# A change to a kernel

A Trainium2 kernel in raw Bass. Each change is traced through the code before it is run; then its result is given, and at the end why.

## The inputs

From the reference program:

~~~python
D_MODEL = 1024
BATCH = 1
SEQ = 256
DEPTH = 1
N_META = 16
N_HEADS = 16
N_KV_HEADS = 4
HEAD_DIM = 64
Q_PER_KV = N_HEADS // N_KV_HEADS
Q_DIM = N_HEADS * HEAD_DIM
KV_DIM = N_KV_HEADS * HEAD_DIM
WINDOW = 128
ATT_BLOCK = 128
N_BUCKETS = 32
MAX_DISTANCE = 128
SSM_EXPAND = 2
D_INNER = SSM_EXPAND * D_MODEL
SSM_HEAD_DIM = 64
N_SSM_HEADS = D_INNER // SSM_HEAD_DIM
N_GROUPS = 4
HEADS_PER_GROUP = N_SSM_HEADS // N_GROUPS
D_STATE = 128
CONV_WIDTH = 4
CONV_DIM = D_INNER + 2 * N_GROUPS * D_STATE
CHUNK = 128
DT_MIN = 0.001
DT_MAX = 0.1
N_EXPERTS = 32
TOP_K = 4
D_FF = D_MODEL
SWIGLU_ALPHA = 1.702
SWIGLU_LIMIT = 7.0
MOE_BLOCK = 256
N_BRANCHES = 2
EPS = 1e-5
IN_SIZES = (Q_DIM, KV_DIM, KV_DIM, D_INNER, CONV_DIM, N_SSM_HEADS, N_BRANCHES * D_MODEL)
IN_DIM = sum(IN_SIZES)
kernel_name = "hybrid_swa_ssd_moe_block"
_drawn_inputs = setup_inputs
def setup_inputs(seed: int = 0) -> dict:
    key = jax.random.key(seed)
    ks = jax.random.split(key, 24)
    def nrm(k, shape, scale):
        return jax.random.normal(k, shape, jnp.float32) * scale
    def gain(k, shape):
        return 1.0 + nrm(k, shape, 0.02)
    dt0 = jnp.exp(jax.random.uniform(ks[8], (DEPTH, N_SSM_HEADS), jnp.float32)
                  * (math.log(DT_MAX) - math.log(DT_MIN)) + math.log(DT_MIN))
    return {
        "x": nrm(ks[0], (BATCH, SEQ, D_MODEL), 1.0),
        "meta_tokens": nrm(ks[1], (N_META, D_MODEL), 1.0),
        "rel_bias": nrm(ks[2], (N_BUCKETS, N_HEADS), 0.5),
        "norm_mix_g": gain(ks[3], (DEPTH, D_MODEL)),
        "w_in": nrm(ks[4], (DEPTH, D_MODEL, IN_DIM), D_MODEL ** -0.5),
        "attn_sinks": nrm(ks[5], (DEPTH, N_HEADS), 0.5),
        "conv_w": nrm(ks[6], (DEPTH, CONV_WIDTH, CONV_DIM), CONV_WIDTH ** -0.5),
        "conv_b": nrm(ks[7], (DEPTH, CONV_DIM), 0.01),
        "dt_bias": dt0 + jnp.log(-jnp.expm1(-dt0)),
        "a_log": jnp.log(jax.random.uniform(ks[9], (DEPTH, N_SSM_HEADS), jnp.float32, 1.0, 16.0)),
        "d_skip": gain(ks[10], (DEPTH, N_SSM_HEADS)),
        "ssm_norm_g": gain(ks[11], (DEPTH, D_INNER)),
        "w_attn_br": nrm(ks[12], (DEPTH, Q_DIM, D_MODEL), Q_DIM ** -0.5),
        "w_ssm_br": nrm(ks[13], (DEPTH, D_INNER, D_MODEL), D_INNER ** -0.5),
        "w_out": nrm(ks[14], (DEPTH, D_MODEL, D_MODEL), D_MODEL ** -0.5),
        "norm_ffn_g": gain(ks[15], (DEPTH, D_MODEL)),
        "w_router": nrm(ks[16], (DEPTH, D_MODEL, N_EXPERTS), D_MODEL ** -0.5),
        "b_router": nrm(ks[17], (DEPTH, N_EXPERTS), 0.01),
        "w_exp_in": nrm(ks[18], (DEPTH, N_EXPERTS, D_MODEL, 2 * D_FF), D_MODEL ** -0.5),
        "b_exp_in": nrm(ks[19], (DEPTH, N_EXPERTS, 2 * D_FF), 0.01),
        "w_exp_out": nrm(ks[20], (DEPTH, N_EXPERTS, D_FF, D_MODEL), D_FF ** -0.5),
        "b_exp_out": nrm(ks[21], (DEPTH, N_EXPERTS, D_MODEL), 0.01),
        "norm_final_g": gain(ks[22], (D_MODEL,)),
    }
def setup_inputs(seed=0):
    import zlib
    import numpy as np
    out = dict(_drawn_inputs(seed))
    spreads = {}
    factors = {'attn_sinks': 8.0, 'b_exp_in': 8.0, 'b_exp_out': 8.0, 'norm_final_g': 2.83}
    for name, (base, spread) in spreads.items():
        noise = np.random.default_rng([zlib.crc32(name.encode()), seed]).standard_normal(out[name].shape)
        drawn = base * np.exp(spread * noise) if base else spread * noise
        out[name] = jnp.asarray(drawn.astype(out[name].dtype))
    for name, factor in factors.items():
        out[name] = (out[name] * factor).astype(out[name].dtype)
    return out
~~~

## The kernel

This version passes the check below. Parts that the changes do not touch are left out, as marked.

~~~python
import math
from contextlib import ExitStack
import numpy as np
import concourse.bass as bass
from concourse import mybir
F32 = mybir.dt.float32
BF16 = mybir.dt.bfloat16
U32 = mybir.dt.uint32
I32 = mybir.dt.int32
ALU = mybir.AluOpType
ACT = mybir.ActivationFunctionType
AX = mybir.AxisListType.X
P = 128
D = 1024
KT = D // P
META = 16
SEQ = 256
NT = META + SEQ
BLK = 128
HEADS, KV, HD = 16, 4, 64
NB, MAXD, WINDOW = 32, 128, 128
DI = 2048
SH = 32
# ... lines 24 to 27 left out
E = 32
FF = 1024
CAP = 64
PASSES = SEQ // CAP
EPS = 1e-5
# ... lines 33 to 39 left out
SLOTS = 12
SLOT = 2048
FSLOTS = 7
PARTS = 6
BUF = 2 * SLOT
NEG = -1e30
VL = 400
LK = NT + META + BLK
def distance_one_hots():
# ... lines 49 to 56 left out
    oh = np.zeros((NB + 1, 2, VL), np.float32)
# ... lines 58 to 61 left out
    def __init__(self, eng, sem, base=0):
        self.eng, self.sem, self.base, self.n = eng, sem, base, 0
    def link(self, ins):
        self.n += 1
        ins.then_inc(self.sem, 1)
        self.eng.wait_ge(self.sem, self.base + self.n)
def hybrid_layer(nc, x, meta, rel, g_mix, w_in, sinks, conv_w, conv_b, dt_bias, a_log, d_skip, g_ssm,
                 w_att, w_ssm, w_out, g_ffn, w_rt, b_rt, w1, b1, w2, b2, g_fin, c_sq, c_oh, out):
    ctx = ExitStack()
    with ctx:
        def sb(name, shape, dt=F32):
            return ctx.enter_context(nc.sbuf_tensor(name, shape, dt))
        def sem(name):
            return ctx.enter_context(nc.semaphore(name))
        ring = sb("ring", [P, SLOTS, SLOT])
        squares = sb("squares", [P, 5, P])
        ident, tri_le, tri_gt, ones, iota2 = (squares[:, i, :] for i in range(5))
        wdt = sb("wdt", [P, KT, SH])
        wrt = sb("wrt", [P, KT, E])
        rows = sb("rows", [P, 2, P])
        cols = sb("cols", [P, 152])
        col_cw, col_cb = cols[:, 0:96], cols[:, 96:120]
        col_gmix, col_gffn, col_gssm = cols[:, 120:128], cols[:, 128:136], cols[:, 136:152]
        dtb, alog, dskip, brt = (sb(n, [P, 32]) for n in ("dtb", "alog", "dskip", "brt"))
        sink_nat, sink_p = sb("sink_nat", [P, HEADS]), sb("sink_p", [P, HEADS])
        half_neg = sb("half_neg", [P, 8])
        ssq, rstd = sb("ssq", [P, 8]), sb("rstd", [P, 8])
        dts = sb("dts", [P, 7, 96])
# ... lines 90 to 94 left out
        def at(off, *shape, dt=F32):
            n = int(np.prod(shape))
            words = n if dt != BF16 else n // 2
            v = arena[:, off:off + words]
            if dt != F32:
                v = v.bitcast(dt)
            if len(shape) == 1:
                return v
            names = "abcd"[:len(shape)]
            return v.rearrange(f"p ({' '.join(names)}) -> p {' '.join(names)}",
                               **{names[i]: shape[i] for i in range(len(shape))})
# ... lines 106 to 110 left out
        R = 11520
# ... lines 112 to 137 left out
        sq_scratch = at(R + 12544, 512)
        yT = at(S0, 16, SEQ)
        mT = at(0, KT, SEQ)
# ... lines 141 to 158 stand in the diff
        SM = R + 13312
        gsel = at(SM, 2, CAP, dt=BF16)
        bsel = at(SM + 64, CAP, dt=BF16)
        pos = at(SM + 96, 2, 40)
        wtok = at(SM + 176, 2, 40)
        ident3 = at(SM + 256, 40)
        ofl = at(SM + 296, 8)
# ... lines 166 to 177 stand in the diff
        bias_rows = nc.dram_tensor("bias_rows", (HEADS, 2, VL), F32, kind="Internal").ap()
        slot_loaded = [sem(f"slot_loaded{i}") for i in range(SLOTS)]
        slot_used = sem("slot_used")
        even_loaded = [sem(f"even_loaded{i}") for i in range(PARTS)]
        odd_loaded = [sem(f"odd_loaded{i}") for i in DOUBLED]
        x_in, const_in, vec_in, row_in, rel_in = (sem(n) for n in ("x_in", "const_in", "vec_in", "row_in", "rel_in"))
        toep_out, toep_in, xres_in, b1_in, b1_spread, b2_in, gfin_in, out_done = (sem(n) for n in (
            "toep_out", "toep_in", "xres_in", "b1_in", "b1_spread", "b2_in", "gfin_in", "out_done"))
        dve_chain, act_chain = sem("dve_chain"), sem("act_chain")
        zeros_set, sq_done, ssq_ready, rstd_ready, un_ready, acc_final, tail_chain = (sem(n) for n in (
            "zeros_set", "sq_done", "ssq_ready", "rstd_ready", "un_ready", "acc_final", "tail_chain"))
        tile_ready, tile_saved = sem("tile_ready"), sem("tile_saved")
        rows_T, cols_saved, tab_ready, avec_ready, avec_saved = (sem(n) for n in (
            "rows_T", "cols_saved", "tab_ready", "avec_ready", "avec_saved"))
        a_ready, cum_ready, decay_ready, alog_exp, nabs_ready, dt_exp = (sem(n) for n in (
            "a_ready", "cum_ready", "decay_ready", "alog_exp", "nabs_ready", "dt_exp"))
        qk_ready, logit_done, max_ready, exp_ready, p_ready, pt_ready, ptm_saved, ptb_saved, pv_ready, ya_saved = (
            sem(n) for n in ("qk_ready", "logit_done", "max_ready", "exp_ready", "p_ready", "pt_ready",
                             "ptm_saved", "ptb_saved", "pv_ready", "ya_saved"))
        conv_ready, csig_ready, xs_ready, tr_ready, tr_saved, xdec0_ready, st0_ready, st0_saved, z_ready, z_saved = (
            sem(n) for n in ("conv_ready", "csig_ready", "xs_ready", "tr_ready", "tr_saved", "xdec0_ready",
                             "st0_ready", "st0_saved", "z_ready", "z_saved"))
        au_ready, seg_ready, e_ready, m_ready, y_ready, y_done, yn_ready = (sem(n) for n in (
# ... lines 201 to 209 stand in the diff
                             "esig_ready", "hs_ready", "hT_ready", "hT_saved"))
        b_ready, gw_ready, ye_saved, last_sc_ready, fin_ready = (sem(n) for n in (
            "b_ready", "gw_ready", "ye_saved", "last_sc_ready", "fin_ready"))
        def cols_of(w, c0, kt=KT, k0=0, n=256):
            return w[k0 * P:(k0 + kt) * P, c0:c0 + n].rearrange("(k p) c -> p k c", p=P)
        def slot_view(s, *shape):
            names = "abc"[:len(shape)]
            return ring[:, s, 0:int(np.prod(shape))].rearrange(
                f"p ({' '.join(names)}) -> p {' '.join(names)}", **{names[i]: shape[i] for i in range(len(shape))})
        chunks = []
        def add(*parts):
# ... lines 221 to 226 left out
        for j in range(2):
            for r in range(0, 4, 2):
                parts = []
# ... lines 230 to 241 left out
        def att_branch_chunk(dp):
            parts = []
# ... lines 244 to 247 left out
            return add(*parts)
        ca = [att_branch_chunk(dp) for dp in range(2)]
        cs = []
        for dp in range(4):
            if dp >= 2:
                ca.append(att_branch_chunk(dp))
# ... lines 254 to 265 stand in the diff
        T_X = 23
        T_Y = T_X + 24
        T_END = T_Y + 16
# ... lines 269 to 274 left out
        released = [None] * FRONT
        released[ck], released[cvv] = (tile_ready, T_K + 2), (tile_ready, T_V + 3)
        for i, n in enumerate(cq):
            released[n] = (tile_ready, T_Q[2 * i + 1] + 1)
        for i, n in enumerate(cx):
            released[n] = (tile_ready, T_X + 2 * i + 2)
        for i, pair in enumerate(cz):
            for n in pair:
                released[n] = (z_ready, 2 * i + 2)
        for dp in range(4):
            for n in cg[dp]:
# ... lines 286 to 293 stand in the diff
            return bank[4 if it else 7]
        GATE_FIRST = 5
        gate_before = [int(t in (1, 4, 6)) for t in range(8)]
# ... lines 297 to 302 left out
        def expert_arrived(eng, i, t, pair, odd):
            _, loaded = expert_buf(i, odd)
            eng.wait_ge(loaded, (pair if i in DOUBLED else t) * 16 + 16)
        w1_v = w1.rearrange("e (s p k) c -> e s p (k c)", p=P, k=2)
        w2_v = w2.rearrange("e (h p r) n -> e h p (r n)", p=P, r=4)
        def expert_sources(e, ahead=0):
            one = bass.ds(e, 1)
            src = [w1_v[ahead:][one, s].rearrange("e p f -> p (e f)") for s in range(4)]
            src += [w2_v[ahead:][one, h].rearrange("e p f -> p (e f)") for h in range(2)]
            return src
        G_PASS, EXP = E + 2, E + 1
        block = ctx.enter_context(nc.Block())
        @block.sync
        def _(sp):
            sp.dma_start(xin[:, 1:3, :], x.rearrange("(c p) d -> p c d", p=P)).then_inc(x_in, 16)
            sp.dma_start(xin[0:META, 0, :], meta).then_inc(x_in, 16)
            sp.wait_ge(row_in, 5 * 16)
            def fetch(i, src, odd):
                dst, loaded = expert_buf(i, odd)
                if i >= 4:
                    dst = dst.rearrange("p (c f) -> p c f", c=2)
                sp.dma_start(dst, src).then_inc(loaded, 16)
            sources = expert_sources(0), expert_sources(1)
            for n, parts in enumerate(chunks):
                if n == ca[0] + FSLOTS + 1:
                    sp.wait_ge(y_done, 8)
                    for i in range(2):
                        fetch(i, sources[0][i], 0)
# ... lines 331 to 351 stand in the diff
                    fetch(i, sources[i], odd)
            def single(sources, odd, used):
                for i in range(DOUBLED.stop, PARTS):
                    sp.wait_ge(slot_used, used + (i + 1))
                    fetch(i, sources[i], odd)
            def step(e, odd, used):
                sources, following = expert_sources(e), expert_sources(e, 1)
                doubled(following, 1 - odd, used)
                single(sources, odd, used)
            def last_two(used):
                single(expert_sources(E - 2), 0, used)
                sources = expert_sources(E - 1)
# ... lines 364 to 374 left out
            with sp.If(more):
# ... lines 376 to 383 left out
                sp.wait_ge(slot_used, PASSES * E * PARTS - PARTS + 1)
            sp.wait_ge(slot_used, E * PARTS - PARTS + 1)
            sp.dma_start(gfin, bass.AP(g_fin.tensor, 0, [[0, P], [1, D]])).then_inc(gfin_in, 16)
            for c in range(2):
                sp.wait_ge(fin_ready, c + 1)
                sp.dma_start(out[c * P:(c + 1) * P, :], fin[:, c, :]).then_inc(out_done, 16)
            sp.wait_ge(out_done, 32)
        @block.gpsimd
# ... lines 392 to 398 stand in the diff
                pool.tensor_tensor(rstd[:, a:b], ssq[:, a:b], half_neg[:, a:b],
                                   ALU.pow).then_inc(rstd_ready, 1)
            rsqrt(0)
            for dst, src, n in ((dtb, dt_bias, SH), (alog, a_log, SH), (dskip, d_skip, SH), (brt, b_rt, E),
                                (sink_nat, sinks, HEADS)):
                pool.dma_start(dst[:, :], bass.AP(src.tensor, 0, [[0, P], [1, n]])).then_inc(vec_in, 16)
            pool.dma_start(wdt[:, :, :], cols_of(w_in, COL_DT, n=SH)).then_inc(vec_in, 16)
            pool.dma_start(wrt[:, :, :].rearrange("p (s k) e -> p s k e", k=2), w_rt.rearrange("(s p k) e -> p s k e", p=P, k=2)).then_inc(vec_in, 16)
# ... lines 407 to 412 left out
            with nc.allow_non_contiguous_dma(reason="short runs of the bias"):
                pool.dma_start(toep[:, :, 0:META], toeplitz(0, 0, META)).then_inc(toep_in, 16)
                pool.dma_start(toep[:, :, META:NT], toeplitz(META, 1, SEQ)).then_inc(toep_in, 16)
                pool.dma_start(toep[:, :, NT:NT + META], toeplitz(BLK, 0, META)).then_inc(toep_in, 16)
                pool.dma_start(toep[:, :, NT + META:LK], toeplitz(BLK + META, 1, BLK)).then_inc(toep_in, 16)
            for n in range(1, 7):
                rsqrt(n)
                if n == 2:
                    pool.wait_ge(y_done, 8)
                    pool.dma_start(xres, x.rearrange("(c p) d -> p c d", p=P)).then_inc(xres_in, 16)
                    pool.wait_ge(tile_ready, T_END)
                    pool.dma_start(b1raw[0:E, :], b1).then_inc(b1_in, 16)
# ... lines 425 to 432 stand in the diff
                        pool.dma_start(ysb[CAP * half:CAP * half + E, :], b2[:, 512 * half:512 * half + 512]).then_inc(b2_in, 16)
        @block.scalar
        def _(act):
# ... lines 436 to 438 left out
            act.dma_start(rows[0:96, 0, :], conv_w.rearrange("w (i c) -> (w i) c", c=P)).then_inc(row_in, 16)
            act.dma_start(rows[96:120, 0, :], conv_b.rearrange("(i c) -> i c", c=P)).then_inc(row_in, 16)
            act.dma_start(rows[0:8, 1, :], g_mix.rearrange("(i c) -> i c", c=P)).then_inc(row_in, 16)
            act.dma_start(gffn4[0:4, :], g_ffn.rearrange("(s c) -> s c", s=4)).then_inc(row_in, 16)
            act.dma_start(rows[8:24, 1, :], g_ssm.rearrange("(i c) -> i c", c=P)).then_inc(row_in, 16)
            def squared(ins, val):
                ins.then_inc(sq_done, 1)
                act.wait_ge(sq_done, val)
            act.wait_ge(x_in, 32)
            act.wait_ge(zeros_set, 1)
            for c, r in ((0, META), (1, P), (2, P)):
                squared(sc.activation(uT.rearrange("p k n -> p (k n)")[0:r, 0:D], xin[0:r, c, :], ACT.Square,
                                      accum_out=ssq[0:r, c:c + 1]), c + 1)
# ... lines 452 to 464 left out
            def saved(ins):
# ... lines 466 to 488 left out
            def att_exp(t):
                act.wait_ge(max_ready, t + 1)
                for half in range(2):
                    for n, (a, b) in enumerate(((0, NT), (NT, LK))):
                        ch.link(sc.activation(logit[:, t % 2, half, a:b], logit[:, t % 2, half, a:b], ACT.Exp,
                                              bias=stats[:, 1, 2 * half + n:2 * half + n + 1],
                                              accum_out=stats[:, 3, 2 * half + n:2 * half + n + 1]))
# ... lines 496 to 582 left out
            for it in range(8):
# ... lines 584 to 588 left out
                squared(sc.activation(sq_scratch, zy[:, c, 512 * g:512 * g + 512], ACT.Square,
                                      accum_out=ssq[:, it:it + 1]), 3 + it + 1)
            for i in range(16):
# ... lines 592 to 616 stand in the diff
            def expert(t):
                for half in range(2):
                    act.wait_ge(glu_ready, t * 2 + half + 1)
                    sc.activation(sig[:, half, :], glu[:, half, :], ACT.Sigmoid, scale=ALPHA).then_inc(esig_ready, 1)
                s2_save(t + 1)
                for half in range(2):
                    act.wait_ge(hT_ready, t * 2 + half + 1)
                    sc.activation(hT[:, half, :, :], bank[4 + half][:, 0:256].rearrange("p (b n) -> p b n", b=2),
                                  ACT.Copy).then_inc(hT_saved, 1)
                act.wait_ge(slot_used, t * PARTS + PARTS)
                sc.activation(ysb, bank[6][:, :], ACT.Copy).then_inc(ye_saved, 1)
            act.wait_ge(s2_ready, 1)
            sc.activation(s2[:, 0:P], bank[6][:, 0:P], ACT.Copy).then_inc(ye_saved, 1)
            sc.activation(s2[:, P:SEQ], bank[6][:, P:SEQ], ACT.Copy).then_inc(s2_saved, 1)
# ... lines 631 to 635 left out
                with act.Fori(E, PASSES * E) as t:
                    expert(t)
# ... lines 638 to 644 stand in the diff
            ch = Chain(dve, dve_chain)
            def done(ins, s, val):
                ins.then_inc(s, 1)
                dve.wait_ge(s, val)
            ch.link(v.memset(half_neg[:, :], -0.5))
            ch.link(v.memset(ssq[:, :], 1.0))
# ... lines 651 to 808 left out
            def ssd_post(it):
# ... lines 810 to 815 left out
                for i in range(2):
                    for j in range(2):
                        src = bank[2 + j][:, :].rearrange("p (q i o d) -> p q i o d", q=2, i=2, o=2)[:, :, i, i, :]
# ... lines 819 to 831 left out
            for it in range(8):
# ... lines 833 to 838 left out
                    group_scale(0)
                if it == 5:
# ... lines 841 to 846 stand in the diff
                    dve.wait_ge(b1_in, 16)
                    ch.link(v.tensor_copy(b1all[0:E, :], b1raw[0:E, :]))
                    ch.link(v.tensor_tensor(b1raw[0:E, :], b1raw[0:E, :], b1all[0:E, :], ALU.subtract))
                    ch.link(v.tensor_copy(b1mid[0:E, :], b1raw[0:E, :]))
                    ch.link(v.tensor_tensor(b1raw[0:E, :], b1raw[0:E, :], b1mid[0:E, :], ALU.subtract))
                    done(v.tensor_copy(b1lo[0:E, :], b1raw[0:E, :]), b1_ready, 1)
# ... lines 853 to 912 stand in the diff
                ins.then_inc(g_ready, 1)
            def bias_row(col):
                v.tensor_copy(bsel[0:3 * E, :], ident3[0:3 * E, bass.ds(col, 1)].to_broadcast([3 * E, CAP])).then_inc(b_ready, 1)
# ... lines 916 to 921 left out
            def usel_save(n):
                dve.wait_ge(gat_ready, n + 1)
                v.tensor_tensor(usel, bank[7][:, :].rearrange("p (k s) -> p k s", k=KT),
                                col_gffn.unsqueeze(2).to_broadcast([P, KT, CAP]), ALU.mult).then_inc(usel_ready, 1)
            def expert(t, e, b):
                for half in range(2):
# ... lines 928 to 932 left out
                    done(v.tensor_scalar(glu[:, half, :], hv[:, :, 0], LIMIT, None, ALU.min), glu_ready, t * 2 + half + 1)
                    ch.link(v.tensor_scalar(lin[:, half, :], hv[:, :, 1], -LIMIT, LIMIT, ALU.max, ALU.min))
                    ch.link(v.scalar_tensor_tensor(lin[:, half, :], lin[:, half, :], 1.0, glu[:, half, :], ALU.add, ALU.mult))
                    dve.wait_ge(esig_ready, t * 2 + half + 1)
                    v.tensor_tensor(hsw[:, half, :], lin[:, half, :], sig[:, half, :], ALU.mult).then_inc(hs_ready, 1)
                usel_save(t + b + 1)
# ... lines 939 to 946 stand in the diff
                    w2x = gwt.rearrange("p c (h s) -> p c h s", h=2)[:, :, :, 0:E]
# ... lines 948 to 954 stand in the diff
            first_of_pass(None)
            base = ch.n
# ... lines 957 to 962 left out
            with dve.If(more):
                after = ch.n
                EXTRA = 1
                with dve.Fori(0, PASSES - 1) as b:
                    ch.base, ch.n = b * (EXTRA + E * PER) + after, 0
                    dve.wait_ge(gw_ready, b * EXP + (EXP + 1))
# ... lines 969 to 975 left out
                        expert(b * E + e + E, e, b + 1)
            tail = Chain(dve, tail_chain)
# ... lines 978 to 984 stand in the diff
                for n in range(2):
                    ins = v.scalar_tensor_tensor(fin[:, c, 512 * n:512 * n + 512], bank[2 * c + n][:, :], rstd[:, 4 + c:5 + c],
# ... lines 987 to 989 left out
        def _(pe):
            tn = nc.tensor
            def mm(o, lhsT, rhs, first, last):
                return tn.matmul(o, lhsT, rhs, start=first, stop=last, skip_group_check=True)
# ... lines 994 to 1117 left out
            def conv_transposes(i):
# ... lines 1119 to 1124 left out
                src = bT[:, i, :] if i < 4 else xs[:, i % 3, :]
# ... lines 1126 to 1216 left out
            for i in range(16):
# ... lines 1218 to 1221 left out
                for c in range(2):
                    ins = tn.transpose(b[:, P * c:P * c + P], zy[:, c, P * i:P * i + P], ident)
                ready(ins)
                if i in (3, 7):
                    branch(1, (i // 4,))
            for j in range(2, 12):
# ... lines 1228 to 1276 stand in the diff
                    for part in range(3):
                        for c in range(2):
                            ins = mm(bank[7][:, CAP * k:CAP * k + CAP], upart[:, part, c, P * k:P * k + P],
                                     gsel[:, c, :], part == 0 and c == 0, part == 2 and c == 1)
                ins.then_inc(gat_ready, 1)
# ... lines 1282 to 1294 left out
            def expert(t, b, pair, odd):
# ... lines 1296 to 1300 left out
                pe.wait_ge(usel_ready, t + b + 1)
                for i in range(4):
                    expert_arrived(pe, i, t, pair, odd)
                    w = expert_buf(i, odd)[0].rearrange("p (k h m c r) -> p k h m c r", k=2, h=2, c=2, r=4)
                    for half in range(2):
                        for kk in range(2):
                            k = 2 * i + kk
                            for c in range(2):
                                ins = mm(bank[4 + half][64 * c:64 * c + 64, :], usel[:, k, :], w[:, kk, half, :, c, :],
                                         False, k == KT - 1)
                        if i == 3 and half == 0:
                            ins.then_inc(hid_ready, 1)
# ... lines 1313 to 1318 stand in the diff
                    pe.wait_ge(hs_ready, t * 2 + half + 1)
                    for q in range(2):
                        ins = tn.transpose(bank[4 + half][:, P * q:P * q + P], hsw[:, half, q::2], ident)
                    ins.then_inc(hT_ready, 1)
                pe.wait_ge(s2_saved, t + 2)
                for half in range(2):
# ... lines 1325 to 1327 left out
                    for c in range(2):
                        for q in range(2):
                            for n in range(2):
                                ins = mm(bank[6][64 * n:64 * n + 64, :], hT[:, half, q, 64 * c:64 * c + 64],
# ... lines 1332 to 1340 stand in the diff
                for odd in range(2):
                    expert(pair * 2 + odd, 0, pair, odd)
            more = pe.value_load(ofl[0:1, 0:1].bitcast(I32), min_val=0, max_val=1)
            with pe.If(more):
                with pe.Fori(0, PASSES - 1) as b:
                    gather(b * G_PASS + G_PASS)
# ... lines 1347 to 1385 left out
~~~

## The check

Each version is built for the chip and then run in the instruction-level simulator with its race detector on. The run must end, and the outputs must be finite and agree with the reference within bounds. A version can fail by a data race, a semaphore race, a deadlock, NaN or inf, wrong values, a read of memory that it has not written, or a refusal by the build. The simulator fills memory that was never written with NaN and refuses most reads of bytes that still belong to an earlier tile.

## Change 1, to the kernel above

~~~diff
--- before.py
+++ after.py
@@ -141,18 +141,20 @@
         gsig = ring[:, SLOTS - 2:SLOTS, :].rearrange("p s (a b) -> p (s a) b", b=512)
         gmul = at(R + 12288, 2, 512)
         gffn4 = at(2176, 256)
-        acc = xres = ures = at(4224, 2, D)
-        un = at(R + 4096, 2, D)
-        u2T = at(2176, KT, SEQ)
+        acc = xres = at(4224, 2, D)
+        squared_out = at(R + 4096, 512)
+        u2T = at(R + 12288, KT, P)
         upart = at(R + 10240, 3, 2, D, dt=BF16)
         b1raw = at(R + 10240, 2 * FF)
         b1all = at(10496, 2 * FF, dt=BF16)
         b1mid, b1lo = at(R + 4096, 2 * FF, dt=BF16), at(R + 5120, 2 * FF, dt=BF16)
-        ysb = at(4224, 512)
-        rt = at(4736, 16, 64)
-        glu, sig = at(4736, 2, 256), at(5248, 2, 256)
-        s2 = at(5760, SEQ)
-        gwt = at(6016, 2, P)
+        ysb, glu = at(R + 12288, 512), at(R + 12800, 2, 256)
+        sig = at(4224, 2, 256)
+        s2 = wdt[:, :, :].rearrange("p k h -> p (k h)")
+        gwt = rows[:, :, :]
+        router_words = dts[:, :, :].rearrange("p a b -> p (a b)")
+        lg, mk, left, off, expl = (router_words[:, 64 * i:64 * i + 64].rearrange("p (c e) -> p c e", c=2) for i in range(5))
+        gsel0 = router_words[:, 320:448].rearrange("p (c n) -> p c n", c=2)
         usel = at(R + 4096, KT, CAP)
         hT = at(R + 4608, 2, 2, P)
         lin = hsw = at(R + 5120, 2, 256)
@@ -166,12 +168,10 @@
         maskb = at(SM + 304, 2, E, dt=BF16)
         tri_lt_b, ones_b = at(SM + 336, P, dt=BF16), at(SM + 400, P, dt=BF16)
         topv, negm, wsum = at(SM + 464, 2, 8), at(SM + 480, 2, 1), at(SM + 484, 2, 1)
-        topi = at(SM + 488, 2, 8).bitcast(U32)
-        topf, tope = at(SM + 504, 2, 8), at(SM + 520, 2, 8)
         def ring_pair(j):
             return ring[:, 2 * j:2 * j + 2, :].rearrange("p s w -> p (s w)")
         even_bufs = [at(6400, BUF), ring_pair(4), at(R, BUF), at(R + 6144, BUF), ring_pair(1), ring_pair(5)]
-        odd_bufs = [ring_pair(0), ring_pair(2), ring_pair(3), at(0, BUF)]
+        odd_bufs = [ring_pair(3), ring_pair(2), ring_pair(0), at(0, BUF)]
         DOUBLED = range(len(odd_bufs))
         gfin, fin = odd_bufs[0][:, 0:D], odd_bufs[0][:, D:3 * D].rearrange("p (c d) -> p c d", c=2)
         bank = [ctx.enter_context(nc.psum_tensor(f"bank{i}", [P, 512], F32)) for i in range(8)]
@@ -201,9 +201,10 @@
             "au_ready", "seg_ready", "e_ready", "m_ready", "y_ready", "y_done", "yn_ready"))
         gate_ready, gate_saved, branch_used, gsig_ready, m_done, h_ready, h_done = (sem(n) for n in (
             "gate_ready", "gate_saved", "branch_used", "gsig_ready", "m_done", "h_ready", "h_done"))
-        u2_ready, u2_saved, lg_ready, b2_cleared, topexp_in, topexp_ready, mask_ready, rank_ready, up_done, resid_done = (
-            sem(n) for n in ("u2_ready", "u2_saved", "lg_ready", "b2_cleared", "topexp_in", "topexp_ready", "mask_ready", "rank_ready", "up_done", "resid_done",
-                             ))
+        u2_ready, u2_saved, u2_last_saved, lg_ready, b2_cleared, topexp_in, topexp_ready, mask_ready, rank_ready, u_ready = (
+            sem(n) for n in ("u2_ready", "u2_saved", "u2_last_saved", "lg_ready", "b2_cleared", "topexp_in", "topexp_ready",
+                             "mask_ready", "rank_ready", "u_ready"))
+        wo_half, gat_half = sem("wo_half"), sem("gat_half")
         b1_ready, flag_ready, hid_ready = sem("b1_ready"), sem("flag_ready"), sem("hid_ready")
         g_ready, gat_ready, s2_ready, s2_saved, usel_ready, glu_ready, esig_ready, hs_ready, hT_ready, hT_saved = (
             sem(n) for n in ("g_ready", "gat_ready", "s2_ready", "s2_saved", "usel_ready", "glu_ready",
@@ -254,12 +255,15 @@
             cs.append([add((K8, cols_of(w_ssm, 256 * dp, k0=k0))) for k0 in (0, 8)])
         co = [add((lambda s: slot_view(s, 2, 1024), cols_of(w_out, 0, kt=2, k0=2 * i, n=1024))) for i in range(4)]
         FRONT = len(chunks)
-        loaded_at, seen = [], [0] * SLOTS
+        slot_of = [n % FSLOTS for n in range(FRONT - 4)] + [4, 5, 0, 1]
+        loaded_at, seen, before, held = [], [0] * SLOTS, [], [None] * SLOTS
         for n, parts in enumerate(chunks):
-            seen[n % FSLOTS] += 16 * len(parts)
-            loaded_at.append(seen[n % FSLOTS])
+            seen[slot_of[n]] += 16 * len(parts)
+            loaded_at.append(seen[slot_of[n]])
+            before.append(held[slot_of[n]])
+            held[slot_of[n]] = n
         def arrived(eng, n):
-            eng.wait_ge(slot_loaded[n % FSLOTS], loaded_at[n])
+            eng.wait_ge(slot_loaded[slot_of[n]], loaded_at[n])
         T_U, T_K, T_V = 0, 8, 10
         T_DT, T_DTT = 17, 19
         T_Q = [13, 14, 15, 16, 18, 20, 21, 22]
@@ -286,8 +290,6 @@
                 released[n] = (gate_ready, 2 * dp + 2)
             for bi, n in enumerate((ca[dp], *cs[dp])):
                 released[n] = (branch_used, branch_order.index((dp, bi)) + 1)
-        for n in co:
-            released[n] = (h_ready, 2)
         def z_bank(it):
             return bank[5 if it else 3]
         def cb_bank(it):
@@ -331,21 +333,24 @@
                 if n == co[0]:
                     sp.wait_ge(tile_ready, T_END)
                     fetch(2, sources[0][2], 0)
+                if n == co[2]:
+                    sp.wait_ge(*released[held[FSLOTS - 1]])
+                    fetch(0, sources[1][0], 1)
                 if n >= FSLOTS:
-                    sp.wait_ge(*released[n - FSLOTS])
+                    sp.wait_ge(*released[before[n]])
                 for dst, src in parts:
-                    sp.dma_start(dst(n % FSLOTS), src).then_inc(slot_loaded[n % FSLOTS], 16)
+                    sp.dma_start(dst(slot_of[n]), src).then_inc(slot_loaded[slot_of[n]], 16)
             def first_experts():
                 sp.wait_ge(branch_used, 12)
                 fetch(3, sources[0][3], 0)
                 fetch(4, sources[0][4], 0)
                 sp.wait_ge(m_done, 8)
                 fetch(5, sources[0][5], 0)
-                sp.wait_ge(h_ready, 2)
-                for i in range(3):
+                sp.wait_ge(wo_half, 1)
+                fetch(1, sources[1][1], 1)
+                sp.wait_ge(h_ready, 3)
+                for i in range(2, 4):
                     fetch(i, sources[1][i], 1)
-                sp.wait_ge(lg_ready, 1)
-                fetch(3, sources[1][3], 1)
             def doubled(sources, odd, used):
                 for i in DOUBLED:
                     sp.wait_ge(slot_used, used + (i + 1))
@@ -392,7 +397,7 @@
         def _(pool):
             pool.dma_start(ohs[0:NB + 1, :, :], c_oh).then_inc(rel_in, 16)
             pool.dma_start(tab[0:NB, 0, :], rel).then_inc(rel_in, 16)
-            norms = ((0, 3), (0, 4), (4, 8), (0, 1), (1, 2), (4, 5), (5, 6))
+            norms = ((0, 3), (0, 4), (4, 8), (4, 5), (5, 6), (4, 5), (5, 6))
             def rsqrt(n):
                 pool.wait_ge(ssq_ready, n + 1)
                 a, b = norms[n]
@@ -425,8 +430,8 @@
                     pool.wait_ge(b1_ready, 1)
                     pool.dma_start(b1all[E:2 * E, :], b1mid[0:E, :]).then_inc(b1_spread, 16)
                     pool.dma_start(b1all[2 * E:3 * E, :], b1lo[0:E, :]).then_inc(b1_spread, 16)
-                if n == 3:
-                    pool.wait_ge(up_done, 1)
+                if n == 4:
+                    pool.wait_ge(lg_ready, 2)
                     pool.memset(ysb, 0.0).then_inc(b2_cleared, 1)
                     pool.wait_ge(b2_cleared, 1)
                     for half in range(2):
@@ -592,25 +597,36 @@
                 act.wait_ge(tile_ready, T_Y + i + 1)
                 saved(sc.activation(yT[:, i, :], bank[4 + i % 4][:, 0:SEQ], ACT.Copy,
                                     scale=col_gssm[:, i:i + 1]))
-            for c in range(2):
-                act.wait_ge(h_done, 2 * c + 2)
-                act.wait_ge(b1_spread, 32)
-                squared(sc.activation(un[:, c, :], acc[:, c, :], ACT.Square, accum_out=ssq[:, c:c + 1]), 11 + c + 1)
-                for k in range(KT):
-                    if k % 4 == 0:
-                        act.wait_ge(u2_ready, 2 * c + k // 4 + 1)
-                    ins = sc.activation(u2T[:, k, P * c:P * c + P], bank[4 + 2 * c + k // 4][:, P * (k % 4):P * (k % 4) + P],
+            def h_square(c, n):
+                act.wait_ge(h_ready, 1 if c == 0 else 2 + n)
+                squared(sc.activation(squared_out, bank[2 * c + n][:, :], ACT.Square,
+                                      accum_out=ssq[:, 2 * c + n:2 * c + n + 1]), 11 + 2 * c + n + 1)
+            def u2_save(group, c, ks):
+                act.wait_ge(u2_ready, group)
+                for k in ks:
+                    ins = sc.activation(u2T[:, k, :], bank[4 + 2 * c + k // 4][:, P * (k % 4):P * (k % 4) + P],
                                         ACT.Copy, scale=col_gffn[:, k:k + 1])
-                    if k % 4 == 3:
-                        ins.then_inc(u2_saved, 1)
+                ins.then_inc(u2_saved, 1)
+            def u_norm(c):
+                act.wait_ge(u2_ready, 2 if c == 0 else 5)
+                act.wait_ge(rstd_ready, 4 + c)
+                sc.activation(acc[:, c, :], acc[:, c, :], ACT.Copy, scale=rstd[:, 4 + c:5 + c]).then_inc(u_ready, 1)
+            act.wait_ge(b1_spread, 32)
+            h_square(0, 0)
+            h_square(0, 1)
+            u2_save(1, 0, range(4))
+            u2_save(2, 0, range(4, 8))
+            h_square(1, 0)
+            u_norm(0)
+            act.wait_ge(lg_ready, 1)
+            u2_save(3, 1, range(4))
+            h_square(1, 1)
+            u2_save(4, 1, (4, 5))
+            u_norm(1)
             act.wait_ge(topexp_in, 1)
             for c in range(2):
-                ins = sc.activation(tope[:, c, 0:4], topv[:, c, 0:4], ACT.Exp, bias=negm[:, c, :],
-                                    accum_out=wsum[:, c, :])
-                if c:
-                    ins.then_inc(topexp_ready, 1)
-                else:
-                    ch.link(ins)
+                ins = sc.activation(expl[:, c, :], lg[:, c, :], ACT.Exp, bias=negm[:, c, :])
+            ins.then_inc(topexp_ready, 1)
             def s2_save(n):
                 act.wait_ge(s2_ready, n + 1)
                 sc.activation(s2, bank[6][:, 0:SEQ], ACT.Copy).then_inc(s2_saved, 1)
@@ -638,7 +654,7 @@
             for i in range(4):
                 act.wait_ge(last_sc_ready, i + 1)
                 squared(sc.activation(glu.rearrange("p a b -> p (a b)"), bank[i][:, :], ACT.Square,
-                                      accum_out=ssq[:, i:i + 1]), 13 + i + 1)
+                                      accum_out=ssq[:, i:i + 1]), 15 + i + 1)
         @block.vector
         def _(dve):
             v = nc.vector
@@ -841,6 +857,13 @@
                     group_norm(0)
             group_scale(1)
             group_norm(1)
+            ch.link(v.tensor_tensor(tri_lt_b, tri_le, ident, ALU.subtract))
+            ch.link(v.tensor_copy(ones_b, ones))
+            ch.link(v.memset(pos, -1.0))
+            ch.link(v.memset(wtok, 0.0))
+            ch.link(v.memset(ident3, 0.0))
+            for i in range(3):
+                ch.link(v.tensor_copy(ident3[E * i:E * i + E, 0:E], ident[E * i:E * i + E, E * i:E * i + E]))
             dve.wait_ge(gsig_ready, 8)
             for d in range(8):
                 if d == 6:
@@ -853,60 +876,52 @@
                 dve.wait_ge(branch_used, branch_done(d // 2))
                 ch.link(v.tensor_tensor(gmul[:, d % 2, :], gsig[:, d, :], bank[d % 4][:, :], ALU.mult))
                 done(v.tensor_tensor(mT[:, d, :], gmul[:, d % 2, 0:256], gmul[:, d % 2, 256:512], ALU.add), m_done, d + 1)
-            dve.wait_ge(xres_in, 16)
+            def h_save(c, s0, s1, count):
+                n = s0 // 2
+                done(v.tensor_copy(acc[:, c, :].rearrange("p (s k q) -> p s q k", s=4, k=2)[:, s0:s1, :, :],
+                                   bank[2 * c + n][:, 256 * (s0 % 2):256 * (s0 % 2) + 256 * (s1 - s0)].rearrange(
+                                       "p (s q k) -> p s q k", s=s1 - s0, k=2)), h_done, count)
+            def h_scale(c):
+                dve.wait_ge(sq_done, 11 + 2 * c + 2)
+                ch.link(v.tensor_tensor(ssq[:, 4 + c:5 + c], ssq[:, 2 * c:2 * c + 1], ssq[:, 2 * c + 1:2 * c + 2], ALU.add))
+                done(v.tensor_scalar(ssq[:, 4 + c:5 + c], ssq[:, 4 + c:5 + c], 1.0 / D, EPS, ALU.mult, ALU.add), ssq_ready, 4 + c)
+            def choose(c):
+                dve.wait_ge(lg_ready, c + 1)
+                dve.wait_ge(rstd_ready, 4 + c)
+                ch.link(v.scalar_tensor_tensor(lg[:, c, :], bank[4][:, E * c:E * c + E], rstd[:, 4 + c:5 + c], brt[:, :],
+                                               ALU.mult, ALU.add))
+                ch.link(v.max(topv[:, c, :], lg[:, c, :]))
+                ch.link(v.tensor_scalar(negm[:, c, :], topv[:, c, 0:1], -1.0, None, ALU.mult))
+                ch.link(v.memset(topv[:, c, 4:8], 3e38))
+                ch.link(v.match_replace(left[:, c, :], topv[:, c, :], lg[:, c, :], -3e38))
+                done(v.tensor_tensor(maskb[:, c, :], lg[:, c, :], left[:, c, :], ALU.not_equal), mask_ready, c + 1)
+                ch.link(v.tensor_tensor(mk[:, c, :], lg[:, c, :], left[:, c, :], ALU.not_equal))
+            dve.wait_ge(h_ready, 1)
+            h_save(0, 0, 2, 1)
+            h_save(0, 2, 4, 2)
+            h_scale(0)
+            dve.wait_ge(h_ready, 2)
+            h_save(1, 0, 2, 3)
+            dve.wait_ge(h_ready, 3)
+            h_save(1, 2, 3, 4)
+            h_save(1, 3, 4, 5)
+            h_scale(1)
+            dve.wait_ge(u2_ready, 5)
+            v.tensor_tensor(u2T[:, 6:8, :], bank[7][:, 256:512].rearrange("p (k n) -> p k n", k=2),
+                            col_gffn[:, 6:8].unsqueeze(2).to_broadcast([P, 2, P]), ALU.mult).then_inc(u2_last_saved, 1)
+            choose(0)
+            choose(1)
+            done(v.tensor_scalar(off, mk, -1000.0, 1000.0, ALU.mult, ALU.add), topexp_in, 1)
+            dve.wait_ge(rank_ready, 1)
+            ch.link(v.tensor_tensor(pos[:, :, 0:E], bank[5][:, 0:64].rearrange("p (c e) -> p c e", c=2), off, ALU.add))
             for c in range(2):
-                dve.wait_ge(h_ready, c + 1)
-                for n in range(2):
-                    done(v.tensor_tensor(acc[:, c, 512 * n:512 * n + 512], bank[2 * c + n][:, :],
-                                         xres[:, c, 512 * n:512 * n + 512], ALU.add), h_done, 2 * c + n + 1)
-                dve.wait_ge(sq_done, 12 + c)
-                done(v.tensor_scalar(ssq[:, c:c + 1], ssq[:, c:c + 1], 1.0 / D, EPS, ALU.mult, ALU.add), ssq_ready, 4 + c)
-                dve.wait_ge(rstd_ready, 4 + c)
-                dve.wait_ge(b1_spread, 32)
-                done(v.tensor_scalar(un[:, c, :].rearrange("p (s k q) -> p s q k", s=4, k=2),
-                                     acc[:, c, :].rearrange("p (s q k) -> p s q k", s=4, k=2),
-                                     rstd[:, c:c + 1], None, ALU.mult), un_ready, 4 + c)
-                ch.link(v.tensor_copy(upart[:, 0, c, :], un[:, c, :]))
-                dve.wait_ge(resid_done, c + 1)
-                ch.link(v.tensor_tensor(ures[:, c, :], un[:, c, :], upart[:, 0, c, :], ALU.subtract))
-                ch.link(v.tensor_copy(upart[:, 1, c, :], ures[:, c, :]))
-                ch.link(v.tensor_tensor(ures[:, c, :], ures[:, c, :], upart[:, 1, c, :], ALU.subtract))
-                done(v.tensor_copy(upart[:, 2, c, :], ures[:, c, :]), up_done, c + 1)
-            ch.link(v.tensor_tensor(tri_lt_b, tri_le, ident, ALU.subtract))
-            ch.link(v.tensor_copy(ones_b, ones))
-            ch.link(v.memset(pos, -1.0))
-            ch.link(v.memset(wtok, 0.0))
-            ch.link(v.memset(ident3, 0.0))
-            for i in range(3):
-                ch.link(v.tensor_copy(ident3[E * i:E * i + E, 0:E], ident[E * i:E * i + E, E * i:E * i + E]))
-            dve.wait_ge(lg_ready, 1)
-            lg, mk = rt[:, 0:2, 0:E], rt[:, 4:6, 0:E]
-            oh, woh = (rt[:, r0:r0 + 4, :].rearrange("p r q -> p (r q)").rearrange("p (c k e) -> p c k e", c=2, k=4)
-                       for r0 in (8, 12))
-            ch.link(v.tensor_tensor(lg, bank[4][:, 0:64].rearrange("p (c e) -> p c e", c=2),
-                                    brt[:, :].unsqueeze(1).to_broadcast([P, 2, E]), ALU.add))
-            for c in range(2):
-                ch.link(v.max(topv[:, c, :], lg[:, c, :]))
-                ch.link(v.max_index(topi[:, c, :], topv[:, c, :], lg[:, c, :]))
-                ch.link(v.tensor_copy(topf[:, c, :], topi[:, c, :]))
-            done(v.tensor_scalar(negm, topv[:, :, 0:1], -1.0, None, ALU.mult), topexp_in, 1)
-            for c in range(2):
-                ch.link(v.tensor_tensor(oh[:, c, :, :], iota2[:, 0:E].unsqueeze(1).to_broadcast([P, 4, E]),
-                                        topf[:, c, 0:4].unsqueeze(2).to_broadcast([P, 4, E]), ALU.is_equal))
-                ch.link(v.tensor_reduce(mk[:, c, :], oh[:, c, :, :].rearrange("p k e -> p e k"), AX, ALU.add))
-            done(v.tensor_copy(maskb, mk), mask_ready, 1)
+                ins = v.tensor_scalar(gsel0[:, c, :], iota2[:, 0:CAP], pos[:, c, 0:1], None, ALU.is_equal)
+            ins.then_inc(g_ready, 1)
             dve.wait_ge(topexp_ready, 1)
+            ch.link(v.tensor_tensor(expl, expl, mk, ALU.mult))
+            ch.link(v.tensor_reduce(wsum, expl, AX, ALU.add))
             ch.link(v.reciprocal(wsum, wsum))
-            ch.link(v.tensor_tensor(tope[:, :, 0:4], tope[:, :, 0:4], wsum.to_broadcast([P, 2, 4]), ALU.mult))
-            for c in range(2):
-                ch.link(v.tensor_tensor(woh[:, c, :, :], oh[:, c, :, :],
-                                        tope[:, c, 0:4].unsqueeze(2).to_broadcast([P, 4, E]), ALU.mult))
-                ch.link(v.tensor_reduce(wtok[:, c, 0:E], woh[:, c, :, :].rearrange("p k e -> p e k"), AX, ALU.add))
-            dve.wait_ge(rank_ready, 1)
-            ps = pos[:, :, 0:E]
-            ch.link(v.scalar_tensor_tensor(ps, bank[5][:, 0:64].rearrange("p (c e) -> p c e", c=2), 1.0, mk,
-                                           ALU.add, ALU.mult))
-            ch.link(v.tensor_scalar(ps, ps, -1.0, None, ALU.add))
+            ch.link(v.tensor_tensor(wtok[:, :, 0:E], expl, wsum.to_broadcast([P, 2, E]), ALU.mult))
             def slots_of(col):
                 for c in range(2):
                     ins = v.tensor_scalar(gsel[:, c, :], iota2[:, 0:CAP], pos[:, c, bass.ds(col, 1)], None, ALU.is_equal)
@@ -939,8 +954,14 @@
                 slots_of(e + 2)
                 bias_row(e + 1)
                 slot_weights(e + 1, t + 2)
+            def split_u(c):
+                ch.link(v.tensor_copy(upart[:, 0, c, :], acc[:, c, :]))
+                for part in range(1, 3):
+                    ch.link(v.tensor_tensor(acc[:, c, :], acc[:, c, :], upart[:, part - 1, c, :], ALU.subtract))
+                    ch.link(v.tensor_copy(upart[:, part, c, :], acc[:, c, :]))
             def first_of_pass(b):
-                slots_of(0)
+                if b is not None:
+                    slots_of(0)
                 bias_row(0)
                 if b is None:
                     ch.link(v.memset(gwt, 0.0))
@@ -948,7 +969,17 @@
                     v.tensor_copy(w2x, wtok[:, :, 0:E].unsqueeze(2).to_broadcast([P, 2, 2, E])).then_inc(gw_ready, 1)
                     ch.link(v.tensor_reduce(ofl[:, 1:2], bank[5][:, 64:96], AX, ALU.max))
                     done(v.tensor_scalar(ofl[:, 0:1].bitcast(I32), ofl[:, 1:2], float(CAP), None, ALU.is_gt), flag_ready, 1)
-                usel_save(0 if b is None else b * EXP)
+                if b is None:
+                    dve.wait_ge(gat_half, 1)
+                    ch.link(v.tensor_tensor(usel[:, 0:4, :], bank[7][:, 0:256].rearrange("p (k s) -> p k s", k=4),
+                                            col_gffn[:, 0:4].unsqueeze(2).to_broadcast([P, 4, CAP]), ALU.mult))
+                    dve.wait_ge(gat_ready, 1)
+                    v.tensor_tensor(usel[:, 4:8, :], bank[7][:, 256:512].rearrange("p (k s) -> p k s", k=4),
+                                    col_gffn[:, 4:8].unsqueeze(2).to_broadcast([P, 4, CAP]), ALU.mult).then_inc(usel_ready, 1)
+                    for c in range(2):
+                        split_u(c)
+                else:
+                    usel_save(b * EXP)
                 slots_of(1)
                 slot_weights(0, 1 if b is None else b * E + 1)
             PER = 4
@@ -978,7 +1009,7 @@
             tail.link(v.memset(ofl[:, 2:3], 0.0))
             dve.wait_ge(gfin_in, 16)
             for c in range(2):
-                dve.wait_ge(sq_done, 13 + 2 * c + 2)
+                dve.wait_ge(sq_done, 15 + 2 * c + 2)
                 tail.link(v.tensor_tensor(ssq[:, 4 + c:5 + c], ssq[:, 2 * c:2 * c + 1], ssq[:, 2 * c + 1:2 * c + 2], ALU.add))
                 done(v.tensor_scalar(ssq[:, 4 + c:5 + c], ssq[:, 4 + c:5 + c], 1.0 / D, EPS, ALU.mult, ALU.add), ssq_ready, 6 + c)
                 dve.wait_ge(rstd_ready, 6 + c)
@@ -1228,49 +1259,70 @@
                 if branch_order[j][1]:
                     pe.wait_ge(tile_saved, T_Y + 8 * branch_order[j][1])
                 branch(j)
-            def ffn_transposes(c):
-                pe.wait_ge(un_ready, 4 + c)
-                for k in range(KT):
-                    ins = tn.transpose(bank[4 + 2 * c + k // 4][:, P * (k % 4):P * (k % 4) + P], un[:, c, P * k:P * k + P], ident)
-                    if k % 4 == 3:
-                        ins.then_inc(u2_ready, 1)
-            def router(c):
-                for k in range(KT):
-                    if k % 4 == 0:
-                        pe.wait_ge(u2_saved, 2 * c + k // 4 + 1)
-                    ins = mm(bank[4][:, E * c:E * c + E], u2T[:, k, P * c:P * c + P], wrt[:, k, :], k == 0, k == KT - 1)
+            def w_out_part(c, i, ns):
+                wo = slot_view(slot_of[co[i]], 2, 1024)
+                for n in ns:
+                    for k in range(2):
+                        ins = mm(bank[2 * c + n][:, :], mT[:, 2 * i + k, BLK * c:BLK * c + BLK],
+                                 wo[:, k, 512 * n:512 * n + 512], False, i == 3 and k == 1)
                 return ins
             def residual(c):
-                pe.wait_ge(h_done, 2 * c + 2)
                 for n in range(2):
-                    ins = mm(bank[2 * c + n][:, :], ident, acc[:, c, 512 * n:512 * n + 512], True, True)
-                ins.then_inc(resid_done, 1)
+                    pe.wait_ge(m_done, 5 + 2 * c + n)
+                    mm(bank[2 * c + n][:, :], ident, xres[:, c, 512 * n:512 * n + 512], True, False)
+            def ffn_transposes(c, ks, saved):
+                pe.wait_ge(h_done, saved)
+                for k in ks:
+                    ins = tn.transpose(bank[4 + 2 * c + k // 4][:, P * (k % 4):P * (k % 4) + P], acc[:, c, P * k:P * k + P], ident)
+                ins.then_inc(u2_ready, 1)
+            def router(c, ks):
+                for k in ks:
+                    ins = mm(bank[4][:, E * c:E * c + E], u2T[:, k, :], wrt[:, k, :], k == 0, k == KT - 1)
+                return ins
+            pe.wait_ge(xres_in, 16)
             for c in range(2):
-                for i in range(4):
+                residual(c)
+                for i in range(2):
                     arrived(pe, co[i])
-                    if c == 0:
-                        pe.wait_ge(m_done, max(6, 2 * i + 2))
-                    wo = slot_view(co[i] % FSLOTS, 2, 1024)
-                    for k in range(2):
-                        for n in range(2):
-                            ins = mm(bank[2 * c + n][:, :], mT[:, 2 * i + k, BLK * c:BLK * c + BLK],
-                                     wo[:, k, 512 * n:512 * n + 512], i == 0 and k == 0, i == 3 and k == 1)
-                    if i == 3:
-                        ins.then_inc(h_ready, 1)
-                    if c and i == 1:
-                        ffn_transposes(0)
-                    if c and i == 2:
-                        router(0)
-                        residual(0)
-            residual(1)
-            ffn_transposes(1)
-            router(1).then_inc(lg_ready, 1)
-            pe.wait_ge(mask_ready, 1)
+                    ins = w_out_part(c, i, range(2))
+            ins.then_inc(wo_half, 1)
+            pe.wait_ge(m_done, 8)
+            for i in range(2, 4):
+                arrived(pe, co[i])
+                ins = w_out_part(0, i, range(2))
+            ins.then_inc(h_ready, 1)
+            w_out_part(1, 2, (0,))
+            ffn_transposes(0, range(4), 1)
+            ffn_transposes(0, range(4, 8), 2)
+            w_out_part(1, 3, (0,)).then_inc(h_ready, 1)
+            w_out_part(1, 2, (1,))
+            pe.wait_ge(u2_saved, 2)
+            router(0, range(KT)).then_inc(lg_ready, 1)
+            ffn_transposes(1, range(4), 3)
+            w_out_part(1, 3, (1,)).then_inc(h_ready, 1)
+            pe.wait_ge(u2_saved, 3)
+            router(1, range(4))
+            ffn_transposes(1, (4, 5), 4)
+            ffn_transposes(1, (6, 7), 5)
+            pe.wait_ge(u2_saved, 4)
+            router(1, (4, 5))
+            pe.wait_ge(u2_last_saved, 1)
+            router(1, (6, 7)).then_inc(lg_ready, 1)
+            pe.wait_ge(mask_ready, 2)
             mm(bank[5][:, 0:E], tri_lt_b, maskb[:, 0, :], True, True)
             mm(bank[5][:, E:2 * E], ones_b, maskb[:, 0, :], True, False)
             mm(bank[5][:, E:2 * E], tri_lt_b, maskb[:, 1, :], False, True)
             mm(bank[5][:, 2 * E:3 * E], ones_b, maskb[:, 0, :], True, False)
             mm(bank[5][:, 2 * E:3 * E], ones_b, maskb[:, 1, :], False, True).then_inc(rank_ready, 1)
+            def gather_first():
+                pe.wait_ge(u_ready, 2)
+                pe.wait_ge(g_ready, 1)
+                for k in range(KT):
+                    for c in range(2):
+                        ins = mm(bank[7][:, CAP * k:CAP * k + CAP], acc[:, c, P * k:P * k + P], gsel0[:, c, :], c == 0, c == 1)
+                    if k == 3:
+                        ins.then_inc(gat_half, 1)
+                ins.then_inc(gat_ready, 1)
             def gather(n):
                 pe.wait_ge(g_ready, n + 1)
                 for k in range(KT):
@@ -1313,6 +1365,7 @@
                     ins.then_inc(slot_used, 1)
                 gather_wait = t * 1 + b * 2 + 1
                 gather(gather_wait)
+                pe.wait_ge(b2_in, 32)
                 scatter(t)
                 weight_transposes(t + b + 1)
                 for half in range(2):
@@ -1332,9 +1385,8 @@
                                          w[:, c, q, 512 * n:512 * n + 512],
                                          half == 0 and c == 0 and q == 0, half == 1 and c == 1 and q == 1)
                     ins.then_inc(slot_used, 1)
-            gather(0)
+            gather_first()
             weight_transposes(0)
-            pe.wait_ge(b2_in, 32)
             pe.wait_ge(b1_spread, 32)
             pe.wait_ge(flag_ready, 1)
             with pe.Fori(0, E // 2) as pair:
~~~

### Trace

1. Hunks in order.
- Arena: `acc = xres` at 4224; `squared_out` at R+4096 (512 words); `u2T` at R+12288 (1024 words). `ysb` moves to R+12288 and `glu` to R+12800; `sig` to 4224. `s2` goes into `wdt`, `gwt` into `rows`, the router words and `gsel0` into `dts`.
- `topi`, `topf`, `tope` go; `odd_bufs` are reordered to pairs 3, 2, 0.
- Semaphores: `u2_last_saved`, `u_ready`, `wo_half`, `gat_half` added; `up_done`, `resid_done` removed.
- `slot_of` replaces `n % FSLOTS`; the `co` chunks sit in slots 4, 5, 0, 1, and the SP waits follow.
- Pool: `norms`, and the `ysb` memset now waits `lg_ready` 2.
- ACT: `h_square`, `u2_save`, `u_norm`, an Exp over all experts; the tail `sq_done` base goes from 13 to 15.
- DVE: `h_save`, `h_scale`, `choose`, full-width softmax, `split_u`.
- PE: residual in PSUM by identity, split w_out, interleaved transposes and router, `gather_first`, and the `b2_in` wait moved into `expert`.

2. Small containers. `wdt` has 8*32 = 256 words and `s2` needs 256. `rows` has 2*128 words, as `gwt` needs. `dts` has 7*96 = 672; the router views end at 320 and `gsel0` at 448. All fit.

3. Weight slots. `co[0]`, `co[1]` are in slots 4, 5, and pair 2 is refilled after `wo_half`, which is placed on the last c=1 matmul of i=1. `co[2]`, `co[3]` are in slots 0, 1, refilled after `h_ready` 3. Increments of `h_ready` come at the ends of c=0, of c=1 n=0 and of c=1 n=1; the third follows the last read of mT and of slots 0, 1. The buffer `at(0, BUF)` ends at 4096, below `acc` at 4224. Pair 3 is slots 6 and 7, and SP waits for the last holder of slot 6 before fetching it. Closed by `sp.wait_ge(h_ready, 3)` and `held[FSLOTS - 1]`.

4. Square counts. Earlier squares are 3 + 8 = 11. `h_square` makes 12 to 15. `h_scale(0)` waits 13 and `h_scale(1)` waits 15. The tail continues 16 to 19, and DVE waits 17 and 19. The counts agree. `ssq_ready` 4 and 5 are met by rsqrt n=3 and n=4, whose ranges (4,5) and (5,6) match `rstd[:, 4 + c:5 + c]`.

5. w_out banks. Does the residual write a bank that DVE still reads? The gate loop reads `bank[d % 4]` and signals `m_done` d+1. Bank 2c+n is last read at d = 4+2c+n, so the value is 5+2c+n, exactly the wait in `residual`. Its start=True matmul clears the bank's bits and the later ones accumulate. Closed.

6. `u2T` reuse. c=0 is saved by ACT and read by `router(0)`; ACT waits `lg_ready` 1 before `u2_save(3, ...)`. For c=1 the first four k are saved as 3, k 4 and 5 as 4, and k 6 and 7 by DVE. DVE waits `u2_ready` 5, which PE raises after `router(0)` in its order, and `lg_ready` 1 precedes it. Router waits cover each group. Closed by the `u2_saved` and `u2_last_saved` waits.

7. Bank 4 in `choose(0)`. DVE raises `u2_last_saved`, then waits only `lg_ready` 1 and reads `bank[4][:, 0:32]`. PE, on `u2_last_saved`, writes `bank[4][:, 32:64]` in `router(1, (6, 7))`. Nothing orders this read and write on one bank and the same quadrants. The Trainium skill's PSUM page says that TensorE writing and VectorE reading one bank and quadrant at once collide even at disjoint columns. Likewise `u2_save(4, ...)` reads `bank[7][:, 0:256]` while PE transposes k 6 and 7 into 256:512. These are hazards of timing; whether the detector counts disjoint columns is not settled by the printed lines.

8. New homes of `ysb` and `glu`: are those words free? The unchanged line is `upart = at(R + 10240, 3, 2, D, dt=BF16)`. Elements: 3*2*1024 = 6144; `at` halves for BF16, giving 3072 words. The range is R+10240 to R+13312, ending exactly at SM. One part is 1024 words: part 0 R+10240, part 1 R+11264, part 2 R+12288. Within part 2, c=0 takes R+12288 to R+12800 and c=1 takes R+12800 to R+13312. `ysb` is R+12288 to R+12800, and `glu` R+12800 to R+13312. The overlap is complete: `ysb` is `upart[:, 2, 0]`, and `glu` is `upart[:, 2, 1]`.

9. Are the lifetimes disjoint? Pool, after `lg_ready` 2, runs `pool.memset(ysb, 0.0)` and then two DMAs of b2 into partitions 0 to 31 and 64 to 95, signalled on `b2_in`. DVE later runs `split_u(0)`, whose part 2 copy writes all partitions of the same words. Before it DVE waits for `gat_half` and `gat_ready`; those come from `gather_first`, which needs `u_ready` 2 and `g_ready` 1. `u_ready` needs `rstd_ready` 5, raised before Pool's memset, not after it. No wait on that path covers `b2_cleared` or `b2_in`; the only printed new `b2_in` wait is PE's, before `scatter(t)`. So the b2 writes and the DVE copy are unordered.

10. Could a lucky schedule save it? If b2 lands first, `split_u` overwrites it before scatter uses it; if b2 lands second, part 2 is lost. In `expert` t=0, DVE writes `glu` and ACT writes `ysb`, while each `gather` reads `upart[:, 2, c, ...]` for all later experts. The first `glu` write at t=0 comes after `split_u` in DVE order and destroys part 2 for c=1; PE's `gather` for the next expert then reads it. No ordering makes both uses valid. The later ACT write of `ysb`, after `slot_used`, destroys c=0 for later gathers too.

11. Remaining places. `sig` over `acc` at 4224: `split_u` reads `acc` before DVE raises `glu_ready`, which ACT awaits, so that is ordered. `squared_out` over `b1mid` waits `b1_spread` 32. `usel` over `squared_out` comes after `gat_half`, hence after `u_ready`. `match_replace` gets 3e38 in places 4 to 7, so only four logits change.

12. Weighing. The certain fault is that `ysb` and `glu` lie on the third part of `upart`. It is met first as the unordered b2 DMA (and Pool memset) against the DVE write in `split_u`, with the race detector on. Wrong values would follow if no race were reported. The bank 4 and bank 7 accesses point to the same class. The forecast is a data race.

Verdict before the run: it fails with a data race (chance of passing: 4 in 100).

### Result

The version failed with a data race.

~~~text
PsumBankConflict: PSUM bank conflict (core 0): Activation READ(bank0) and the earlier DVE READ(bank0) both use PSUM bank 0, partitions 0-31, and nothing orders them: the earlier instruction is DVE instruction #442 and engine Activation is only synchronized with DVE instructions through #441.
Prior Instruction I-2426 : DVE TensorCopy wait:S[h_ready]>=1 out=[dt.float32@arena_set+4224:[[25408, 128], [256, 2], [1, 128], [128, 2]]] in=[dt.float32@bank0_set:[[512, 128], [1, 512]]]  update:S[h_done]++1
Current Instruction I-1217 : ACT Activation wait:S[h_ready]>=1 out=[dt.float32@arena_set+15616:[[25408, 128], [1, 512]], dt.float32@ssq_set:[[8, 128], [1, 1]]] in=[dt.float32@bank0_set:[[512, 128], [1, 512]], 0, 1, 0] func=ActivationFunctionType.Square  update:S[sq_done]++1
~~~

## Trying a fix

ACT and DVE both read bank 0 after `h_ready` 1: `h_square` squares it with `act.wait_ge(h_ready, 1 if c == 0 else 2 + n)`, while `h_save(0, 0, 2, 1)`, DVE #442, copies it to 4224. ACT knows DVE only through #441. The new wait in `h_square` sets this off; banks 1 to 3 share it. ACT must wait for the copies of its bank: `h_done` 1, 2, 3, 5. The same slip stands at bank 7 (`u2_save(4, ...)` against transposes 6 and 7 and the DVE read), at bank 4 (`choose(0)`), and at bank 7 under `gat_half`. Behind them, `ysb` and `glu` cover `upart` part 2, as steps 8 to 10 found. `ysb` needs words outside both live `acc` and `upart`: R+5632 to R+6144, past `lin`; `glu` can follow `sig`.

~~~diff
--- before.py
+++ after.py
@@ -149,5 +149,5 @@
         b1all = at(10496, 2 * FF, dt=BF16)
         b1mid, b1lo = at(R + 4096, 2 * FF, dt=BF16), at(R + 5120, 2 * FF, dt=BF16)
-        ysb, glu = at(R + 12288, 512), at(R + 12800, 2, 256)
+        ysb, glu = at(R + 5632, 512), at(4736, 2, 256)
         sig = at(4224, 2, 256)
         s2 = wdt[:, :, :].rearrange("p k h -> p (k h)")
@@ -205,5 +205,5 @@
             sem(n) for n in ("u2_ready", "u2_saved", "u2_last_saved", "lg_ready", "b2_cleared", "topexp_in", "topexp_ready",
                              "mask_ready", "rank_ready", "u_ready"))
-        wo_half, gat_half = sem("wo_half"), sem("gat_half")
+        wo_half = sem("wo_half")
         b1_ready, flag_ready, hid_ready = sem("b1_ready"), sem("flag_ready"), sem("hid_ready")
         g_ready, gat_ready, s2_ready, s2_saved, usel_ready, glu_ready, esig_ready, hs_ready, hT_ready, hT_saved = (
@@ -599,5 +599,5 @@
                                     scale=col_gssm[:, i:i + 1]))
             def h_square(c, n):
-                act.wait_ge(h_ready, 1 if c == 0 else 2 + n)
+                act.wait_ge(h_done, (1, 2, 3, 5)[2 * c + n])
                 squared(sc.activation(squared_out, bank[2 * c + n][:, :], ACT.Square,
                                       accum_out=ssq[:, 2 * c + n:2 * c + n + 1]), 11 + 2 * c + n + 1)
@@ -887,5 +887,5 @@
                 done(v.tensor_scalar(ssq[:, 4 + c:5 + c], ssq[:, 4 + c:5 + c], 1.0 / D, EPS, ALU.mult, ALU.add), ssq_ready, 4 + c)
             def choose(c):
-                dve.wait_ge(lg_ready, c + 1)
+                dve.wait_ge(lg_ready, 2)
                 dve.wait_ge(rstd_ready, 4 + c)
                 ch.link(v.scalar_tensor_tensor(lg[:, c, :], bank[4][:, E * c:E * c + E], rstd[:, 4 + c:5 + c], brt[:, :],
@@ -971,10 +971,5 @@
                     done(v.tensor_scalar(ofl[:, 0:1].bitcast(I32), ofl[:, 1:2], float(CAP), None, ALU.is_gt), flag_ready, 1)
                 if b is None:
-                    dve.wait_ge(gat_half, 1)
-                    ch.link(v.tensor_tensor(usel[:, 0:4, :], bank[7][:, 0:256].rearrange("p (k s) -> p k s", k=4),
-                                            col_gffn[:, 0:4].unsqueeze(2).to_broadcast([P, 4, CAP]), ALU.mult))
-                    dve.wait_ge(gat_ready, 1)
-                    v.tensor_tensor(usel[:, 4:8, :], bank[7][:, 256:512].rearrange("p (k s) -> p k s", k=4),
-                                    col_gffn[:, 4:8].unsqueeze(2).to_broadcast([P, 4, CAP]), ALU.mult).then_inc(usel_ready, 1)
+                    usel_save(0)
                     for c in range(2):
                         split_u(c)
@@ -1304,6 +1299,6 @@
             router(1, range(4))
             ffn_transposes(1, (4, 5), 4)
+            pe.wait_ge(u2_saved, 4)
             ffn_transposes(1, (6, 7), 5)
-            pe.wait_ge(u2_saved, 4)
             router(1, (4, 5))
             pe.wait_ge(u2_last_saved, 1)
@@ -1321,6 +1316,4 @@
                     for c in range(2):
                         ins = mm(bank[7][:, CAP * k:CAP * k + CAP], acc[:, c, P * k:P * k + P], gsel0[:, c, :], c == 0, c == 1)
-                    if k == 3:
-                        ins.then_inc(gat_half, 1)
                 ins.then_inc(gat_ready, 1)
             def gather(n):
~~~

Each ACT square now follows the DVE copies of its bank, and banks 4 and 7 pass between engines only after a completed access. No cycle appears: `h_done` 5 needs only `h_ready` 3, and `u2_saved` 4 needs only `u2_ready` 4 and that square. `ysb` lies over `b1lo`, dead after `b1_spread`; `glu` is first written after `split_u`. The risks are a left-out view at R+5632 and a further fault hidden behind the first message. Chance of passing: 77 in 100.

The patched version passed the check.

The pass confirms that the patched version, not run on a chip, orders these accesses; no hunk was tested alone. It cures the faults but gives up the half-gather and the overlap of `choose(0)` with the second router's end. "ACT must wait" is too strong: DVE could wait instead. "`h_done` 5 needs only `h_ready` 3" is false: `h_scale(0)` before it needs `sq_done` 13. `u2_saved` 4 also follows `lg_ready` 1 and `rstd_ready` 4.

## Why change 1 failed

The deciding rule is on the Trainium skill's PSUM page: no two of TensorE, ScalarE and VectorE may be in one bank and quadrant at once, reads against reads included. Before the change ACT squared `acc`, a sum held in SBUF, after `act.wait_ge(h_done, 2 * c + 2)`, so these squares did not read banks 0 to 3.

On a chip. Harm comes when the reads overlap: the page measured ScalarE read against VectorE read raising `PSUM_COLLISION`, with mostly wrong data.

The trace in hindsight. The outcome was reached by a wrong cause: steps 8 to 10 decided it on `ysb` and `glu` inside `upart`. Step 4 recounted `h_square`'s semaphore values but did not compare its bank operand with `h_save`'s.

Step 12, "It is met first as the unordered b2 DMA", is false: the first report is the ACT read against the DVE read of one bank. Step 7, "then waits only `lg_ready` 1", is false: `choose(0)` also waits `rstd_ready` 4, which does not order the router write. Step 10, "PE's `gather` for the next expert then reads it", is too strong for t=0: PE raises `hid_ready` before that gather, and the gather's `g_ready` wait is met by `slots_of(1)`, so nothing printed orders it after the `glu` write. The gathers after it do read the overwritten words.

The `upart` overlap and the bank 4 and 7 hazards stand in the failing version's code, but its run stopped before showing them. The patched version has none of them: `ysb` at R+5632 ends at R+6144, `glu` is at 4736, `choose` waits `lg_ready` 2, and transposes 6 and 7 wait `u2_saved` 4. No run shows what any of these would have reported alone.

To carry over. When a change adds or moves an engine's access to PSUM, such as a direct read in place of an SBUF copy, list the other engines that read or write that bank in the same quadrants. Check that a wait on completion, in either direction, separates the accesses, since two reads also conflict.
